# A change to a kernel

A Trainium2 kernel in raw Bass. Each change is traced through the code before it is run; then its result is given, and at the end why.

## The inputs

From the reference program:

~~~python
D_MODEL = 1024
BATCH = 1
SEQ = 1024
DEPTH = 1
GLA_HEADS = 4
GLA_DV = D_MODEL // GLA_HEADS
GLA_DK = GLA_DV // 2
GLA_RANK = 16
GLA_TAU = 16.0
GLA_CHUNK = 64
SWA_HD = 64
SWA_HEADS = D_MODEL // SWA_HD
SWA_KV_HEADS = 2
SWA_WINDOW = 128
ROPE_DIM = SWA_HD // 4
ROPE_THETA = 500000.0
D_FF = 2816
CONV_W = 3
N_BRANCH = 2
LN_EPS = 1e-5
RMS_EPS = 1e-6
ALPHA = (2.0 * DEPTH) ** 0.25
BETA = (8.0 * DEPTH) ** -0.25
N_MOD = 6
SPLITS = (
    GLA_HEADS * GLA_DK,
    GLA_HEADS * GLA_DK,
    GLA_HEADS * GLA_DV,
    GLA_HEADS * GLA_DV,
    GLA_RANK,
    SWA_HEADS * SWA_HD,
    SWA_KV_HEADS * SWA_HD,
    SWA_KV_HEADS * SWA_HD,
    N_BRANCH * D_MODEL,
)
D_IN = sum(SPLITS)
SPLIT_POINTS = tuple(int(v) for v in np.cumsum(SPLITS)[:-1])
_first_inputs = first_inputs
_narrow_inputs = first_inputs
DEPTH_2 = 2
GRID_W = 64
CTX_LEN = 256
N_EVEN = (DEPTH_2 + 1) // 2
N_ODD = DEPTH_2 // 2
NORM_EPS = 1e-6
ROPE_BASE = 10000.0
RET_HEADS = 8
RET_HD = 64
RWKV_HEADS = 8
def setup_inputs(seed=0):
    out = dict(first_inputs(seed))
    for name, value in second_inputs(seed + 1).items():
        if name != "x":
            out[name + "_2"] = value
    return out
def setup_inputs(seed=0):
    import zlib
    import numpy as np
    out = dict(_drawn_inputs(seed))
    spreads = {}
    factors = {}
    for name, (base, spread) in spreads.items():
        noise = np.random.default_rng([zlib.crc32(name.encode()), seed]).standard_normal(out[name].shape)
        drawn = base * np.exp(spread * noise) if base else spread * noise
        out[name] = __import__('jax').numpy.asarray(drawn.astype(out[name].dtype))
    for name, factor in factors.items():
        out[name] = (out[name] * factor).astype(out[name].dtype)
    return out
~~~

## The kernel

This version passes the check below. Parts that the changes do not touch are left out, as marked.

~~~python
import math
from collections import namedtuple
from contextlib import ExitStack, contextmanager
import numpy as np
import concourse.bass as bass
from concourse import mybir
F32 = mybir.dt.float32
I32 = mybir.dt.int32
U32 = mybir.dt.uint32
F32R = mybir.dt.float32r
ALU = mybir.AluOpType
ACT = mybir.ActivationFunctionType
AX_X = mybir.AxisListType.X
P = 128
D = 1024
KC = D // P
SEQ = 1024
NT = SEQ // P
CTX = 256
NTC = CTX // P
ALL = CTX + SEQ
# ... lines 22 to 25 left out
DMA = 16
# ... lines 27 to 30 left out
        def sb(label, shape, dt=F32):
            return mem.enter_context(nc.sbuf_tensor(f"{name}_{label}", shape, dt))
        def ps(label, shape=(P, 512), dt=F32):
# ... lines 34 to 124 left out
        acc = [ps(f"acc{i}") for i in range(nb)]
# ... lines 126 to 224 left out
def gemm_units(s, sb, ps, hi, lo, w, strips, plan):
# ... lines 226 to 230 left out
    acc = [ps(f"g_acc{i}") for i in range(2)]
# ... lines 232 to 235 left out
    first = [min(u for u in range(units) if plan[u].strip == st) for st in range(len(strips))] + [units]
    def ahead(u):
# ... lines 238 to 296 left out
def norm_stage(nc, name, ident, src, row0, ntiles, hT, tok0, norm=None, scale=None, shift=None, weight=None,
               res=None, gate=None, alpha=1.0, affine=None, keep=None, final=None, res_row0=0):
    eps2 = 1e-5 if norm == "ln" else 1e-6
    with stage(nc, name, "rows_in", "x_even", "x_odd", "r_even", "r_odd", "gated", "x_free", "chain", "xn", "turned", "ps_free", "var", "std", "kept_even", "kept_odd", "cols") as (block, s, sb, ps):
# ... lines 301 to 311 left out
        acc = [ps(f"acc{i}") for i in range(4)]
# ... lines 313 to 317 left out
        def _(act):
# ... lines 319 to 330 left out
            with act.Fori(0, ntiles // 2) as i:
                for par in range(2):
# ... lines 333 to 335 left out
                    if norm and final is None:
                        act.wait_ge(s.turned, 2 * i + par + 1)
                        for k in range(KC):
                            bank = 2 * par + k // 4
                            op = act.activation(hT[:, k, bass.ds(i * (2 * P) + (tok0 + par * P), P)],
                                                acc[bank][:, (k % 4) * P:(k % 4 + 1) * P], ACT.Identity,
                                                scale=cols[:, 0, k:k + 1], bias=cols[:, 1, k:k + 1])
# ... lines 343 to 451 left out
GH, GDK, GDV, CH = 4, 128, 256, 64
# ... lines 453 to 455 left out
def project_stage(nc, name, ident, parts, w, tiles, kinds, hi=None, lo=None, gates=None, alpha=1.0, affine=None, norm="rms", final=None):
# ... lines 457 to 462 left out
    with stage(nc, name, "const", "cols", "w_even", "w_odd", "w_hi", "w_lo", "x_even", "x_odd", "silu", "gated", "turned", "y_hi", "y_lo", "mm", "r_out", "r_free",
# ... lines 464 to 484 left out
        acc = [[ps(f"acc{i}{j}") for j in range(2)] for i in range(2)]
# ... lines 486 to 590 left out
        def _(act):
# ... lines 592 to 608 left out
            def step(what, t):
# ... lines 610 to 629 left out
                if what == "back" and hi is not None:
# ... lines 631 to 636 left out
                    for k in range(KC):
                        act.activation(h[:, k, :], pb[k // 4][:, (k % 4) * P:(k % 4 + 1) * P], ACT.Identity,
                                       scale=cols[:, m, 0, k:k + 1], bias=cols[:, m, 1, k:k + 1])
# ... lines 640 to 646 left out
        def _(dve):
# ... lines 648 to 684 left out
            def step(what, t):
# ... lines 686 to 695 left out
                if what == "norm":
# ... lines 697 to 709 left out
                    if t:
                        if hi is not None:
                            dve.wait_ge(s.back, t)
# ... lines 713 to 719 left out
                if what == "back" and hi is not None:
                    dve.wait_ge(s.h_hi, t + 1)
                    dve.tensor_tensor(lo[:, :, rows(tiles[t].row)], h[:], hi[:, :, rows(tiles[t].row)], ALU.subtract).then_inc(s.h_lo, 1)
# ... lines 723 to 732 left out
def gla_stage(nc, ident, P1, w_lr, b_lr, norm_g, t_prefix, t_suffix, t_causal, YB, Y1):
    with stage(nc, "gla", "const", "init", "x_even", "x_odd", "lrT", "lrT_c", "z", "abs", "ln1", "g", "turned", "gsum", "dmid",
# ... lines 735 to 870 left out
        def _(act):
# ... lines 872 to 881 left out
            def body(t, par, more):
# ... lines 883 to 887 left out
                act.activation(e_dn[:], dmid[:], ACT.Exp, scale=-1.0).then_inc(s.e_mid, 1)
# ... lines 889 to 916 left out
        def _(dve):
# ... lines 918 to 924 left out
            def decay(t):
                dve.wait_ge(s.ln1, t + 1)
                dve.scalar_tensor_tensor(g[:], pz[:], 0.0, za[:], ALU.min, ALU.subtract).then_inc(s.g, 1)
            def body(t, par, more=True):
# ... lines 929 to 934 left out
                dve.tensor_tensor(dmid[:], cum, mid[:].broadcast_to([P, 2 * GH, CH]), ALU.subtract).then_inc(s.dmid, 1)
                dve.wait_ge(s.turned, t + 1)
                scale = float(GDK) ** -0.5
# ... lines 938 to 986 left out
NEG = -1.0e30
ROPE_F = 8
# ... lines 989 to 994 left out
def swa_tables():
# ... lines 996 to 999 left out
    first = np.concatenate([np.full((P, P), NEG), cur], 1).astype(np.float32)
    freq = (500000.0 ** (-(np.arange(0, 16, 2, dtype=np.float32) / 16))).astype(np.float32)
    return mask, first, np.tile(freq, NT)[None, :]
# ... lines 1003 to 1026 left out
def in_stage(nc, ident, src, shift_scale, w_in, P1, pos, sinks, t_mask, t_first, t_freq, YB, conds, mods):
    with stage(nc, "g_in", "cond", "silu", "rows_in", "cols_T", "cols", "in_even", "in_odd", "var", "std", "xn", "in_T", "h", "h_hi", "h_lo",
# ... lines 1029 to 1039 left out
        ang = sb("ang", [P, NT, ROPE_F])
        turns = sb("turns", [P, NT, ROPE_F])
        arg = sb("arg", [P, 2, NT, 1, ROPE_F])
# ... lines 1043 to 1240 left out
        def _(act):
# ... lines 1242 to 1284 left out
            def unit(u):
# ... lines 1286 to 1288 left out
                if u == SWA_FROM - 2:
                    act.wait_ge(s.arg, 1)
                    act.activation(cs[:], arg[:], ACT.Sin).then_inc(s.table, 1)
                gemm.split_hi(act, gemm.ahead(u))
                gemm.evacuate_act(act, u)
            def first(t):
# ... lines 1295 to 1300 left out
        def _(dve):
# ... lines 1302 to 1318 left out
            def turn_in(t):
# ... lines 1320 to 1327 left out
                dve.tensor_tensor(lo[:, :, rows(t * P)], h, hi[:, :, rows(t * P)], ALU.subtract).then_inc(s.h_lo, 1)
# ... lines 1329 to 1355 left out
            def angles():
# ... lines 1357 to 1363 left out
                dve.sem_inc(s.arg, 1)
# ... lines 1365 to 1433 left out
            def first(t):
# ... lines 1435 to 1441 left out
def ffn_up_stage(nc, ident, hi, lo, w_up, conv_w, conv_b, fT):
    with stage(nc, "up", "taps_in", "taps_T", "taps", "w_in", "hi_done", "lo_done", "mm", "act_c", "conv", "gelu", "ps_free") as (block, s, sb, ps):
# ... lines 1444 to 1449 left out
        acc = [[ps(f"acc{i}{j}", [P, SEQ]) for j in range(2)] for i in range(2)]
# ... lines 1451 to 1489 left out
        def _(act):
# ... lines 1491 to 1496 left out
            def convolve(j, par):
                for side in range(2):
# ... lines 1499 to 1501 left out
                    act.activation(cv[:, side], acc[par][side][:], ACT.Identity, scale=taps[:, 2, col], bias=taps[:, 3, col]).then_inc(s.act_c, 1)
# ... lines 1503 to 1507 left out
        def _(dve):
# ... lines 1509 to 1514 left out
            def split_lo(j, par):
                dve.wait_ge(s.hi_done, j + 1)
                dve.tensor_tensor(w_lo[:, par], w_buf[:], w_hi[:, par], ALU.subtract).then_inc(s.lo_done, 1)
# ... lines 1518 to 1531 left out
U_RQ, U_RV, U_RZ, U_WZ, U_SHIFT, SHIFT_W, EVEN_IN = 0, 1024, 1536, 2048, 2560, 1792, 4352
HN, HD = 8, 64
BWD_ORDER = [1, 0] + list(range(NTA - 1, NTC - 1, -1))
def retention_tables():
# ... lines 1536 to 1538 left out
    ang = np.concatenate([(t // 64).astype(np.float32)[:, None] * inv, (t % 64).astype(np.float32)[:, None] * inv], -1).astype(np.float32)
# ... lines 1540 to 1548 left out
def retention_stage(nc, ident, U2, decay, t_rope, t_dist, t_qpos, t_kpos, YB2):
    with stage(nc, "ret", "const", "init", "dec", "exps", "dmat", "in0", "in1", "in2", "in3", "in4", "ropes_even", "ropes_odd", "rope_free", "k_dec", "kv",
# ... lines 1551 to 1585 left out
        def ahead(eng, front, back):
# ... lines 1587 to 1600 left out
        def _(sp):
# ... lines 1602 to 1614 left out
            def load_z(i, par):
                sp.dma_start(z[:, par], U2[rows(i * (2 * P) + par * P), U_RZ:U_WZ]).then_inc((s.z_even, s.z_odd)[par], DMA)
# ... lines 1617 to 1652 left out
        def _(pe):
# ... lines 1654 to 1680 left out
            def output(t, par):
# ... lines 1682 to 1686 left out
                for b in range(4):
                    pair = po[:, 2 * b:2 * b + 2, :].rearrange("p h d -> p (h d)")
# ... lines 1689 to 1697 left out
        def _(act):
# ... lines 1699 to 1701 left out
            act.wait_ge(s.dec, 1)
# ... lines 1703 to 1729 left out
        def _(dve):
# ... lines 1731 to 1739 left out
            dve.sem_inc(s.dec, 1)
# ... lines 1741 to 1820 left out
            ahead(dve, decays, norm_gate)
def shift_tables():
    at = np.arange(P)
    shift = 0.5 * (np.abs(at[:, None] - at[None, :]) == 1) - np.eye(P)
    ends = np.zeros((2, 3, P), np.float32)
# ... lines 1826 to 1834 stand in the diff
    def share(slot, slots, pieces):
        return range(slot * pieces // slots, (slot + 1) * pieces // slots) if 0 <= slot < slots else ()
# ... lines 1837 to 1849 stand in the diff
            yield "slot", SLOTS * t
            yield "okk", t
            yield "lora_end", t
            yield "lora_out", t
            if more:
                yield "shift", t + 1
            yield "slot", SLOTS * t + 1
            yield "bonus", t
            if more:
                yield "shift_out", t + 1
                yield "mix", t + 1
            yield "slot", SLOTS * t + 2
            if more:
                yield "low", t + 1
                yield "lora", t + 1
            yield "dirs", t
            yield "slot", SLOTS * t + 3
            yield "dots", t
        yield "spec_out", UNITS - 1
    def in_order(part):
        for what, n in order():
# ... lines 1871 to 1890 stand in the diff
        ends2 = sb("ends2", [2, 3, P])
        diff = sb("diff", [P, SHIFT_W])
        mu_r = sb("mu_r", [P, SHIFT_W])
        rowsb = {n: sb(n, [P, 512]) for n in ("kkr", "kar", "rkr")}
        b_rows = sb("b_rows", [P, 2, 2, 512])
# ... lines 1896 to 1899 left out
        td = sb("td", [P, 2, P])
        tT = sb("tT", [P, 2, P])
        sg = sb("sg", [P, 2, 2, 512])
        okk = sb("okk", [P, 2, 512])
        od = sb("od", [P, 2, 2, 3, 512])
# ... lines 1905 to 1924 stand in the diff
            def load_x(t):
                par = t % 2
                if t >= 2:
                    sp.wait_ge(s.k_done, t - 1)
                    sp.wait_ge((s.rv_even, s.rv_odd)[par], t // 2 * (2 * DMA))
                sp.dma_start(x[:, par], U2p[t * P + 1:(t + 1) * P + 1, U_SHIFT:EVEN_IN]).then_inc((s.x_even, s.x_odd)[par], DMA)
            def load_outside(t):
                if t:
                    sp.wait_ge(s.ring, 8 * (t - 1) + 4)
                for n, row in enumerate((t * P, (t + 1) * P + 1)):
                    sp.dma_start(outside[n:n + 1], U2p[row:row + 1, U_SHIFT:EVEN_IN]).then_inc(s.outside, DMA)
            def store_rv(t):
                par, tile = t % 2, slice(t * P, (t + 1) * P)
                sp.wait_ge(s.mixed, t + 1)
                sp.dma_start(PC[tile, 0:512], x[:, par, 0:512]).then_inc((s.rv_even, s.rv_odd)[par], DMA)
# ... lines 1940 to 1955 stand in the diff
                if what == "front":
                    load_x(0)
                    load_outside(0)
                    sp.dma_start(shift[:], t_shift).then_inc(s.front, DMA)
                    sp.dma_start(ends2[:], t_ends2).then_inc(s.front, DMA)
                    sp.dma_start(mu_r[:], mu.partition_broadcast(P)).then_inc(s.front, DMA)
                    load_x(1)
                    for dst, src in ((rowsb["kkr"], kk_w), (rowsb["kar"], ka), (rowsb["rkr"], rk)):
                        sp.dma_start(dst[:], src.partition_broadcast(P)).then_inc(s.const, DMA)
                    sp.dma_start(lw[:, 0], w2.rearrange("d r n -> (d r) n")).then_inc(s.const, DMA)
                    sp.dma_start(lw[:, 1], a2.rearrange("d r n -> (d r) n")).then_inc(s.const, DMA)
                    load_dec(0)
                    for d in range(2):
                        sp.dma_start(b_rows[:, 0, d], w0[d].partition_broadcast(P)).then_inc(s.const, DMA)
                        sp.dma_start(b_rows[:, 1, d], a0[d].partition_broadcast(P)).then_inc(s.const, DMA)
                    load_dec(1)
                if what == "mix":
                    if t + 1 < NTA:
                        load_outside(t + 1)
# ... lines 1975 to 1984 stand in the diff
                if what == "spec_out" and t % 4 == 3 and t // 4 + 2 < FCH:
                    load_w(t // 4 + 2)
            in_order(part)
            sp.wait_ge(s.rv_even, NTA // 2 * 2 * DMA)
            sp.wait_ge(s.rv_odd, NTA // 2 * 2 * DMA)
        @block.gpsimd
        def _(pool):
# ... lines 1992 to 1998 stand in the diff
                    pool.wait_ge(s.k_done, t + 1)
                    tile, done = slice(t * P, (t + 1) * P), (s.stored_even, s.stored_odd)[par]
# ... lines 2001 to 2010 stand in the diff
                    pool.dma_start(KS[o, fr * P:(fr + 1) * P, n * 2 * HYW:(n + 1) * 2 * HYW], so[:, par].rearrange("p a c -> p (a c)")).then_inc((s.ks_even, s.ks_odd)[par], DMA)
            in_order(part)
# ... lines 2013 to 2020 stand in the diff
                if what == "sine":
                    wt, src = ((w1s, feats[0:33]), (w2s, hid))[t]
                    if t == 0:
                        pe.wait_ge(s.f_const, 4 * DMA)
                    else:
                        pe.wait_ge(s.sine, 1)
                    for hf in range(2):
# ... lines 2028 to 2050 stand in the diff
                    for n in range(2):
                        op = pe.transpose(pt[:, n, :], td[:, n, :], ident[:])
                    op.then_inc(s.turned, 1)
                if what == "shift":
                    if t == 0:
                        pe.wait_ge(s.front, 3 * DMA)
                    pe.wait_ge((s.x_even, s.x_odd)[t % 2], (t // 2 + 1) * DMA)
                    pe.wait_ge(s.outside, (t + 1) * (2 * DMA))
                    kind = 1 if t == NTC - 1 else 2 if t == NTC else 0
                    for n, (c, e) in enumerate(PARTS):
                        use = 8 * t + n
                        if use >= 3:
                            pe.wait_ge(s.freed, use - 2)
                        bank = ring[use % 3][:, 0:e - c]
                        pe.matmul(bank, shift[:], x[:, t % 2, c:e], start=True, stop=False)
                        pe.matmul(bank, ends2[:, kind], outside[:, c:e], start=False, stop=True).then_inc(s.ring, 1)
                if what in ("lora", "lora_end"):
                    if t == 0:
                        pe.wait_ge(s.const, 9 * DMA)
                    pe.wait_ge(s.tT, t + 1)
                    for n, d in ((0, 0), (0, 1), (1, 0)) if what == "lora" else ((1, 1),):
                        use, half = 8 * t + 4 + 2 * n + d, slice(d * 64, (d + 1) * 64)
                        pe.wait_ge(s.freed, use - 2)
                        pe.matmul(ring[use % 3][:], tT[half, n, :], lw[half, n, :], start=True, stop=True).then_inc(s.ring, 1)
            in_order(part)
        @block.scalar
        def _(act):
            for n, v in enumerate((b1, f1, b2, f2)):
                act.dma_start(cols[:, n:n + 1], v.rearrange("(p a) -> p a", a=1), allow_slow_non_contiguous=True).then_inc(s.f_cols, DMA)
            def part(what, t):
                par = t % 2
                if what == "sine":
                    act.wait_ge(s.arg, t + 1)
                    act.activation(hid, arg, ACT.Sin).then_inc(s.sine, 1)
                if what == "low":
                    act.wait_ge(s.mixed, t + 1)
                    if t:
                        act.wait_ge(s.turned, t)
                    act.activation(td[:, 0, :], x[:, par, 1536:1664], ACT.Tanh)
                    act.activation(td[:, 1, :], x[:, par, 1664:1792], ACT.Copy)
                    act.drain()
                    act.sem_inc(s.tanh, 1)
                    if t:
                        act.wait_ge(s.ring, 8 * t)
                    act.wait_ge(s.turned, t + 1)
                    act.activation(tT[:], pt[:], ACT.Copy).then_inc(s.tT, 1)
                if what == "norm":
                    act.wait_ge(s.norm_sq, t + 1)
                    act.activation(ss[:], ss[:], ACT.Sqrt).then_inc(s.root, 1)
                if what == "lora_out":
                    act.wait_ge(s.lora_b, t + 1)
                    act.activation(sg[:], sg[:], ACT.Sigmoid).then_inc(s.sig, 1)
                if what == "spec_out":
                    act.wait_ge(s.s_mm, t + 1)
                    if t >= 2:
                        act.wait_ge(s.s_out, t - 1)
                    act.activation(odd[:, par], acc[:, 2 * par + 1], ACT.Copy).then_inc(s.odd_out, 1)
            in_order(part)
        @block.vector
        def _(dve):
            kf = kk[:].rearrange("p h d -> p (h d)")
# ... lines 2112 to 2122 stand in the diff
                    halves = lambda v: v.rearrange("p (a c) -> p a c", a=2)
                    dve.tensor_scalar(halves(ang), acc[0:64, 0:2], cols[:, 2 * t:2 * t + 1], cols[:, 2 * t + 1:2 * t + 2], ALU.add, ALU.mult)
                    dve.drain()
                    reduced_sine(dve, arg, ang, turns, 0.0)
                    dve.sem_inc(s.arg, 1)
                if what == "shift_out":
                    if t == 0:
                        dve.wait_ge(s.front, 3 * DMA)
                    for n, (c, e) in enumerate(PARTS):
                        use = 8 * t + n
                        dve.wait_ge(s.ring, use + 1)
                        dve.tensor_tensor(diff[:, c:e], ring[use % 3][:, 0:e - c], mu_r[:, c:e], ALU.mult).then_inc(s.freed, 1)
# ... lines 2135 to 2155 left out
                if what == "lora_out":
                    for n in range(2):
                        for d in range(2):
                            use = 8 * t + 4 + 2 * n + d
                            dve.wait_ge(s.ring, use + 1)
                            dve.tensor_tensor(sg[:, n, d], ring[use % 3][:], b_rows[:, n, d], ALU.add).then_inc(s.freed, 1)
# ... lines 2162 to 2165 left out
                if what == "dirs":
# ... lines 2167 to 2171 left out
                    for d in range(2):
                        dve.scalar_tensor_tensor(sg[:, 1, d], sg[:, 1, d], 1.0, rowsb["kar"][:], ALU.subtract, ALU.mult)
# ... lines 2174 to 2176 left out
                    dve.drain()
                if what == "dots":
                    dve.tensor_tensor(kf, od[:, par, 0, 1], od[:, par, 1, 1], ALU.add)
                    dve.drain()
                    dve.tensor_tensor(kk[:], kk[:], sq[:], ALU.mult)
# ... lines 2182 to 2207 stand in the diff
                        dve.wait_ge((s.ks_even, s.ks_odd)[par], t // 2 * DMA)
                    dve.tensor_tensor(so[:, par, 0], acc[:, 2 * par], odd[:, par], ALU.add)
                    dve.tensor_tensor(so[:, par, 1], acc[:, 2 * par], odd[:, par], ALU.subtract)
                    dve.drain()
                    dve.sem_inc(s.s_out, 1)
            in_order(part)
# ... lines 2214 to 2225 left out
        before = (j < t) if d == 0 else (j > t)
# ... lines 2227 to 2241 left out
def rwkv_stage(nc, ident, PC, PD, t_sums, t_ends, t_pairs, t_level, t_eye16, AD, TD, RW):
# ... lines 2243 to 2263 left out
    def tokens(i, d):
# ... lines 2265 to 2269 left out
    with stage(nc, "rwkv", "const", "init", "in_f", "in_b", "v_f", "v_b", "gsum", "exps", "late", "ew", "turned0", "turned1", "turned_out", "cleared", "amat", "a_out", "mc",
# ... lines 2271 to 2294 left out
        T = sb("T", [P, HN, HD])
# ... lines 2296 to 2313 left out
        def _(sp):
# ... lines 2315 to 2319 left out
            def part(what, n, i, d):
                if what == "load_in":
                    tile = tokens(i, d)
                    wait(sp, s.gsum, (n - 1) * 3)
                    wait(sp, s.ew, n)
                    wait(sp, s.late, n - 1)
                    done = (s.in_f, s.in_b)[d]
                    sp.dma_start(xd[:, d].rearrange("p a n -> p (a n)"), PD[d, tile, :]).then_inc(done, DMA)
                    sp.dma_start(xr[:], PC[tile, 0:512]).then_inc(done, DMA)
                    sp.dma_start(xk[:], PC[tile, 1024:1536]).then_inc(done, DMA)
                    if n == 0:
                        sp.wait_ge(s.init, 1)
                        for k in range(2):
                            for c in range(2):
                                for g, rs in enumerate(halves):
                                    sp.dma_start(half(TD[c][k], g), T0[rs, k]).then_inc(s.zeroed, DMA)
                        sp.wait_ge(s.zeroed, 8 * DMA)
                if what == "load_v":
                    wait(sp, s.m_mm, n - 3)
                    wait(sp, s.o_mm, n - 3)
                    sp.dma_start(v[:, n % 4], PC[tokens(i, d), 512:1024]).then_inc((s.v_f, s.v_b)[d], DMA)
                if what == "tri_out":
                    sp.wait_ge(s.a_out, n * HN + HN)
                    wait(sp, (s.dg_f, s.dg_b)[d], i * DMA)
                    for g, rs in enumerate(halves):
                        sp.dma_start(half(AD[d], g), A[rs, n % 4, :, 0, rs]).then_inc((s.a_st_f, s.a_st_b)[d], DMA)
                if what == "tri_in":
                    sp.wait_ge((s.a_st_f, s.a_st_b)[d], (i + 1) * (2 * DMA))
                    wait(sp, s.solved, n - 1)
                    wait(sp, s.flipped, n - 1)
                    sp.dma_start(dg[:, d], blocks(AD[d])).then_inc((s.dg_f, s.dg_b)[d], DMA)
                if what == "inv_out":
                    wait(sp, (s.t_in_f, s.t_in_b)[d], i * (4 * DMA))
                    sp.wait_ge(s.solved, n + 1)
                    sp.dma_start(blocks(TD[d][0]), inv[:, d, 0]).then_inc((s.t_st_f, s.t_st_b)[d], DMA)
                    sp.wait_ge(s.flipped, n + 1)
                    sp.dma_start(blocks(TD[d][1]), inv[:, d, 1]).then_inc((s.t_st_f, s.t_st_b)[d], DMA)
                if what == "inv_in":
                    sp.wait_ge((s.t_st_f, s.t_st_b)[d], (i + 1) * (2 * DMA))
                    if n >= 2:
                        sp.wait_ge(s.tt_out, (n - 2) * (NL - 1) + 1)
                    for k, dst in enumerate((T0, TT0)):
                        for g, rs in enumerate(halves):
                            sp.dma_start(dst[rs, d], half(TD[d][k], g)).then_inc((s.t_in_f, s.t_in_b)[d], DMA)
            in_order(part)
        @block.gpsimd
        def _(pool):
# ... lines 2367 to 2370 left out
            def part(what, n, i, d):
                if what == "late_keys":
                    pool.wait_ge((s.in_f, s.in_b)[d], (i + 1) * (3 * DMA))
                    pool.wait_ge(s.exps, 2 * n + 2)
                    wait(pool, s.m_mm, n - 3)
                    pool.tensor_tensor(lat[:, n % 4, 0], xd[:, d, 2], ex[:, 3], ALU.mult)
                    pool.tensor_tensor(lat[:, n % 4, 1], xd[:, d, 1], ex[:, 3], ALU.mult)
                    pool.drain()
                    pool.sem_inc(s.late, 1)
                if what == "out_out":
                    pool.wait_ge(s.o_out, n + 1)
                    pool.dma_start(RW[d, tokens(i, d), :], O[:, d]).then_inc((s.stored_f, s.stored_b)[d], DMA)
# ... lines 2383 to 2386 left out
        def _(pe):
            pe.wait_ge(s.const, 5 * DMA)
            def part(what, n, i, d):
# ... lines 2390 to 2402 left out
                if what in ("turn0", "turn1"):
                    first, turned = (0, s.turned0) if what == "turn0" else (2, s.turned1)
# ... lines 2405 to 2490 left out
        def _(act):
            act.wait_ge(s.init, 1)
            def part(what, n, i, d):
# ... lines 2494 to 2558 left out
        def _(dve):
# ... lines 2560 to 2577 left out
            def part(what, n, i, d):
# ... lines 2579 to 2635 left out
def rwkv_out_stage(nc, RW, PC, U2, ln_w, ln_b, YB2):
    with stage(nc, "rwo", "const", "x_even", "x_odd", "bonus", "y_done", "center", "sq", "var", "std", "silu", "stored_even", "stored_odd") as (block, s, sb, ps):
# ... lines 2638 to 2649 left out
        def _(sp):
            sp.dma_start(w_r[:], ln_w.partition_broadcast(P)).then_inc(s.const, DMA)
            sp.dma_start(b_r[:], ln_b.partition_broadcast(P)).then_inc(s.const, DMA)
            def load(i, par):
# ... lines 2654 to 2659 left out
                sp.dma_start(v[:, par].rearrange("p h d -> p (h d)"), PC[t, 512:1024]).then_inc(done, DMA)
                sp.dma_start(dot[:, par, :, 0], PC[t, 1536:1536 + HN]).then_inc(done, DMA)
# ... lines 2662 to 2703 left out
        def _(dve):
            dve.wait_ge(s.const, 2 * DMA)
            with dve.Fori(0, NTA // 2) as i:
                for par in range(2):
# ... lines 2708 to 2717 left out
                    dve.tensor_tensor(h0, h0, mean[:].broadcast_to([P, HN, HD]), ALU.subtract).then_inc(s.center, 1)
# ... lines 2719 to 2736 left out
HYW = 512
NFREQ = SEQ
HALF = NFREQ // 2
FCH = HALF // P
GRID_C, GRID_R = 64, 16
WIN_R, WIN_C = 8, 16
def hyena_tables():
# ... lines 2744 to 2746 left out
    ang = (np.float32(2.0 * math.pi / SEQ) * np.arange(SEQ, dtype=np.float32)[:, None] * bands[None]).astype(np.float32)
    feats = np.concatenate([t, np.cos(ang), -np.sin(ang)], -1).astype(np.float32).T.copy()
# ... lines 2749 to 2751 left out
    both = np.stack([np.cos(th), np.sin(th)], 1).astype(np.float32)
    both = both.reshape(NT // 2, P, 2, 2, FCH, P)
# ... lines 2754 to 2757 left out
    before, behind = np.ones((P, NT), np.float32), np.ones((P, NT), np.float32)
    before[0, 0] = 0.0
# ... lines 2760 to 2913 left out
def conv_stage(nc, name, t_fwd, t_inv, zin, KS, gate, bias, ZO):
    with stage(nc, name, "z_in", "b_in", "f_even", "f_odd", "k_even", "k_odd", "fwd_mm", "odd_out", "read", "prod", "mixed", "i_even", "i_odd",
# ... lines 2916 to 2920 left out
        odd = sb("odd", [P, 2, HYW])
        zz = sb("zz", [P, 2, 2, HYW])
# ... lines 2923 to 2927 left out
        acc = [[[ps(f"acc{i}{n}{r}") for r in range(2)] for n in range(2)] for i in range(2)]
        yac = acc[0][0]
        @block.sync
        def _(sp):
# ... lines 2932 to 2934 left out
            for f in range(FCH):
                if f >= 2:
                    sp.wait_ge(s.fwd_mm, (f - 1) * 2)
                sp.dma_start(w[:, f % 2], t_fwd[f]).then_inc((s.f_even, s.f_odd)[f % 2], DMA)
                if f >= 2:
                    sp.wait_ge(s.prod, f - 1)
                sp.dma_start(ks[:, f % 2].rearrange("p n a c -> p (n a c)"), KS[f * P:(f + 1) * P, :]).then_inc((s.k_even, s.k_odd)[f % 2], DMA)
# ... lines 2942 to 2990 left out
        def _(act):
            for f in range(FCH):
                for n in range(2):
# ... lines 2994 to 2996 left out
                    act.activation(odd[:, n], acc[f % 2][n][1][:], ACT.Copy).then_inc(s.odd_out, 1)
        @block.vector
        def _(dve):
            for f in range(FCH):
                par = f % 2
                for n in range(2):
                    dve.wait_ge(s.odd_out, 2 * f + n + 1)
# ... lines 3004 to 3015 left out
                first, second = prod[:, par, 0], prod[:, par, 1]
# ... lines 3017 to 3044 left out
def na_stage(nc, ident, U3, KV3, BIAS, NA):
# ... lines 3046 to 3051 left out
    with stage(nc, "na", "init", "k_in", "q_in", "v_in", "b_in", "turned", "qk_out", "q_bd", "s_mm", "s_done", "neg_max", "probs",
# ... lines 3053 to 3090 left out
        def _(sp):
# ... lines 3092 to 3100 left out
            sp.dma_start(vl[:, NT:2 * NT - 1], U3[GRID_C:SEQ - GRID_C, O_NV:O_NZ].rearrange("(t p) c -> p t c", p=P)).then_inc(s.v_in, DMA)
# ... lines 3102 to 3109 left out
        def _(pe):
# ... lines 3111 to 3124 left out
            def step(u, par, at):
                if active(at, 0):
# ... lines 3127 to 3132 left out
                    pe.matmul(pS[par][:, WK:NK], qbd[:, par], kT[:, bass.ds(col, CTX)], start=True, stop=True).then_inc(s.s_mm, 1)
# ... lines 3134 to 3180 left out
        def _(dve):
# ... lines 3182 to 3194 left out
            def step(u, par, at):
                if active(at, 0):
                    _, _, off = place(u)
                    if at is None or u + 1 < NU:
                        if at != 0:
                            dve.wait_ge(s.s_mm, u)
                        spread(u + 1, 1 - par)
                    dve.wait_ge(s.s_mm, u + 1)
# ... lines 3203 to 3225 left out
def tables():
    prefix, suffix, causal = gla_tables()
    mask, first, freq = swa_tables()
    rope, dist, q_pos, k_pos = retention_tables()
    shift, ends2 = shift_tables()
    sums, ends, pairs, level, eye16 = rwkv_tables()
    feats, decay, fwd, inv = hyena_tables()
# ... lines 3233 to 3258 left out
def program(nc, T):
    def scratch(name, *shape):
        return nc.dram_tensor(name, shape, F32, kind="Internal").ap()
# ... lines 3262 to 3265 left out
    U2p = scratch("U2p", ALL + 2, EVEN_IN)
    U2 = U2p[1:ALL + 1, :]
    YB2 = scratch("YB2", ALL, D)
    PC, PD = scratch("PC", ALL, 3 * 512 + HN), scratch("PD", 2, ALL, 3 * 512)
    RW = scratch("RW", 2, ALL, 512)
    AD = [scratch(f"AD{d}", HN * NB * (BASE * HD + BASE)) for d in range(2)]
    TD = [[scratch(f"TD{d}{k}", HN * NB * (BASE * HD + BASE)) for k in range(2)] for d in range(2)]
    H1 = scratch("H1", SEQ, D)
    U3p = scratch("U3p", SEQ + 2, ODD_IN)
# ... lines 3275 to 3281 stand in the diff
    part1 = lambda n: mod1[0, n * D:(n + 1) * D]
    part2 = lambda layer, who, n: mod2[layer, who, n * D:(n + 1) * D]
    with nc.sbuf_tensor("ident", [P, P], F32) as ident:
        start_stage(nc, ident, T["t_eye"], (U2p, U3p))
        ada_stage(nc, [([T["c"][0]], T["w_ada"][0][:, 0:2 * D], T["b_ada"][0][0:2 * D], mod1[:, 0:2 * D])])
        rest = [((0,), T["w_ada"][0][:, c:c + MOD_W], T["b_ada"][0][c:c + MOD_W], mod1[:, c:c + MOD_W]) for c in range(2 * D, 6 * D, MOD_W)]
        rest += [((1, 2), T["ada_w_2"][n][:, c:c + MOD_W], T["ada_b_2"][n][c:c + MOD_W], mod2[n][:, c:c + MOD_W]) for n in range(2) for c in range(0, 3 * D, MOD_W)]
        in_stage(nc, ident, x, mod1[0, 0:2 * D], T["w_in"][0], P1, T["positions"][0], T["swa_sinks"][0], T["t_mask"], T["t_first"], T["t_freq"], YB,
# ... lines 3290 to 3292 left out
        with ExitStack() as behind:
# ... lines 3294 to 3298 left out
            gemm_stage(nc, "g_down", fT, None, FC, NT, T["w_down"][0], D1, width=256)
        with split_pair(nc, "h3", ALL) as (hi, lo):
          with nc.sbuf_tensor("h3T", [P, KC, ALL], F32) as hT:
            norm_stage(nc, "n3", ident, X1, 0, NT, hT, CTX, norm="rms", scale=part2(0, 0, 1), shift=part2(0, 0, 0), weight=T["norm_w_2"][0],
                       res=D1, gate=part1(5), alpha=ALPHA, affine=(T["ln2_g"][0], T["ln2_b"][0]), keep=X2)
            norm_stage(nc, "n3c", ident, ctx, 0, NTC, hT, 0, norm="rms", scale=part2(0, 1, 1), shift=part2(0, 1, 0), weight=T["norm_w_2"][0])
            split_stage(nc, "h3s", hT, hi, lo, KC)
          gemm_stage(nc, "g_even", hi, lo, KC, NTA, T["even_w_in_2"][0], U2, width=384)
# ... lines 3307 to 3313 stand in the diff
          project_stage(nc, "proj2", ident, [YB2], T["even_w_out_2"][0],
                        [Tile(t * P, tile(ctx, t), 1, None) for t in range(NTC)] + [Tile(CTX + t * P, tile(X2, t), 0, tile(H1, t)) for t in range(NT)],
                        [Kind(part2(0, who, 2), part2(1, who, 1), part2(1, who, 0), T["norm_w_2"][1]) for who in range(2)], hi, lo)
          odd_stage(nc, ident, hi, lo, T["odd_w_in_2"][0], U3, U3p, KV3, T["hy_conv_w_2"][0], T["hy_conv_b_2"][0], T["t_edges_seq"], VX,
                    T["na_rpb_2"][0], T["t_hot"], BIAS)
        for order, (zin, zout) in enumerate(((VX[:, 0:HYW], Z1), (Z1, Z2))):
            conv_stage(nc, f"conv{order}", T["t_fwd"], T["t_inv"], zin, KS[order], VX[:, (order + 1) * HYW:(order + 2) * HYW], T["hy_bias_2"][0, order], zout)
# ... lines 3321 to 3323 left out
def kernel(**inputs):
# ... lines 3325 to 3327 left out
    arrays, T = {}, {}
    for name, a in list(inputs.items()) + list(tables().items()):
        a = np.ascontiguousarray(a)
        arrays[f"in_{name}"] = a
        T[name] = nc.dram_tensor(f"in_{name}", a.shape, mybir.dt.from_np(a.dtype), kind="ExternalInput").ap()
    T["out"] = nc.dram_tensor("out_y", (1, SEQ, D), F32, kind="ExternalOutput").ap()
# ... lines 3334 to 3336 left out
~~~

## The check

Each version is built for the chip and then run in the instruction-level simulator with its race detector on. The run must end, and the outputs must be finite and agree with the reference within bounds. A version can fail by a data race, a semaphore race, a deadlock, NaN or inf, wrong values, a read of memory that it has not written, or a refusal by the build. The simulator fills memory that was never written with NaN and refuses most reads of bytes that still belong to an earlier tile.

## Change 1, to the kernel above

~~~diff
--- before.py
+++ after.py
@@ -1826,9 +1826,9 @@
     ends[0, 0:2, 0] = 0.5
     ends[1, (0, 2), P - 1] = 0.5
     return shift.astype(np.float32), ends
-def rwkv_prep_stage(nc, ident, U2p, mu, w0, w2, a0, a2, kk_w, ka, rk, t_shift, t_ends2, PC, PD, t_feats, t_decay, w1, b1, f1, w2h, b2, f2, w3, FS, t_fwd, KS):
+def rwkv_prep_stage(nc, ident, U2p, mu, w0, w2, a0, a2, kk_w, ka, rk, t_shift, t_ends2, PC, PD, t_feats, t_decay, w1, b1, f1, w2h, b2, f2, w3, t_fwd, KS):
     SLOTS = 4
-    FILTER_SLOTS, SPEC_FROM = 3 * SLOTS, 4 * SLOTS + 1
+    FILTER_SLOTS, SPEC_FROM = 6, 7
     UNITS = 2 * FCH * 2
     SPEC_SLOTS = NTA * SLOTS - SPEC_FROM
     PARTS = ((0, 512), (512, 1024), (1024, 1536), (1536, SHIFT_W))
@@ -1837,13 +1837,15 @@
     def order():
         yield "front", 0
         yield "sine", 0
-        yield "sine", 1
-        yield "filter", 0
         yield "shift", 0
+        yield "shift_end", 0
         yield "shift_out", 0
         yield "mix", 0
+        yield "sine", 1
         yield "low", 0
         yield "lora", 0
+        yield "pair", 0
+        yield "filter", 0
         for t in range(NTA):
             more = t + 1 < NTA
             yield "norm", t
@@ -1856,6 +1858,7 @@
             yield "slot", SLOTS * t + 1
             yield "bonus", t
             if more:
+                yield "shift_end", t + 1
                 yield "shift_out", t + 1
                 yield "mix", t + 1
             yield "slot", SLOTS * t + 2
@@ -1871,20 +1874,18 @@
             if what != "slot":
                 part(what, n)
                 continue
-            for k in share(n, FILTER_SLOTS, 2 * NT):
-                part("sum" if k % 2 else "scale", k // 2)
-                if k % 2 == 0 and k // 2 + 1 < NT:
-                    part("filter", k // 2 + 1)
-            if n == FILTER_SLOTS:
-                part("load_z", 0)
+            for k in share(n, FILTER_SLOTS, NT):
+                part("scale", k)
+                if k + 1 < NT:
+                    part("filter", k + 1)
             for k in share(n - SPEC_FROM, SPEC_SLOTS, UNITS):
                 if k:
                     part("spec_out", k - 1)
                 part("spec", k)
     with stage(nc, "prep", "front", "const", "x_even", "x_odd", "outside", "mixed", "norm_sq", "root", "tanh", "turned", "tT",
                "ring", "freed", "lora_b", "sig", "k_done", "rv_even", "rv_odd", "stored_even", "stored_odd",
-               "f_const", "f_cols", "h_mm", "arg", "sine", "dec_even", "dec_odd", "w3_mm", "scaled", "f_done", "fs0", "fs1",
-               "z0_in", "z1_in", "w_even", "w_odd", "s_mm", "odd_out", "s_out", "ks_even", "ks_odd") as (block, s, sb, ps):
+               "f_const", "f_cols", "h_mm", "arg", "sine", "dec_even", "dec_odd", "paired", "first", "w3_mm", "scaled",
+               "w_even", "w_odd", "s_mm", "odd_out", "s_out", "ks_even", "ks_odd") as (block, s, sb, ps):
         x = sb("x", [P, 2, SHIFT_W])
         outside = sb("outside", [2, SHIFT_W])
         shift = sb("shift", [P, P])
@@ -1905,20 +1906,18 @@
         dots = sb("dots", [P, 2, HN])
         pt = ps("pt", [P, 2, P])
         ring = [ps(f"ring{n}") for n in range(3)]
-        z = sb("z", [P, 2, 8 * SEQ])
-        feats, ang, turns, arg, hid = (z[0:64, 0, n * SEQ:(n + 1) * SEQ] for n in range(5))
-        w3s = z[0:64, 0, 5 * SEQ:7 * SEQ]
-        dec = z[:, 0, 7 * SEQ:8 * SEQ].rearrange("p (b c) -> p b c", b=2)
-        zz = z[:].rearrange("p o (r t a c) -> p o r t a c", r=2, t=NT // 2, a=2)
+        z = sb("z", [P, 2, 2, NT // 2, 2, HYW])
+        ws = sb("ws", [P, 6 * SEQ])
+        feats, ang, turns, arg, hid = (ws[0:64, n * SEQ:(n + 1) * SEQ] for n in range(5))
+        w3p = ws[0:64, SEQ:3 * SEQ]
+        dec = ws[:, 5 * SEQ:6 * SEQ].rearrange("p (b c) -> p b c", b=2)
+        w = ws[:, 0:4 * SEQ].rearrange("p (b k n q) -> p b k n q", b=2, k=NT, n=2)
+        so = ws[:, 4 * SEQ:6 * SEQ].rearrange("p (b a c) -> p b a c", b=2, a=2)
+        w3s = sb("w3s", [64, 2 * SEQ])
         w1s = sb("w1s", [33, 64])
         w2s = sb("w2s", [64, 64])
         cols = sb("cols", [64, 4])
-        first = sb("first", [P, 1])
-        f = sb("f", [P, 4, HYW])
-        fo = sb("fo", [P, 4, HYW])
-        w = sb("w", [P, 2, NT, 2, P])
         odd = sb("odd", [P, 2, HYW])
-        so = sb("so", [P, 2, 2, HYW])
         acc = ps("acc", [P, 4, HYW])
         @block.sync
         def _(sp):
@@ -1940,16 +1939,12 @@
                 sp.dma_start(PC[tile, 512:1024], x[:, par, 1024:1536]).then_inc((s.rv_even, s.rv_odd)[par], DMA)
             def load_dec(k):
                 if k >= 2:
-                    sp.wait_ge(s.scaled, k - 1)
-                sp.dma_start(dec[:, k % 2], t_decay[k * P:(k + 1) * P, :]).then_inc((s.dec_even, s.dec_odd)[k % 2], DMA)
-            def load_z(o):
-                sp.wait_ge((s.fs0, s.fs1)[o], NT * DMA)
-                if o == 0:
-                    sp.wait_ge(s.scaled, NT)
-                for r in range(2):
-                    sp.dma_start(zz[:, o, r], FS[o].rearrange("(t p r) (a c) -> r p t a c", p=P, r=2, a=2)[r]).then_inc((s.z0_in, s.z1_in)[o], DMA)
+                    sp.wait_ge(s.scaled, 4 * (k - 1))
+                sp.dma_start(dec[:, k % 2], t_decay.rearrange("(t p r) c -> t r p c", p=P, r=2)[k // 2, k % 2]).then_inc((s.dec_even, s.dec_odd)[k % 2], DMA)
             def load_w(c):
-                if c >= 2:
+                if c < 2:
+                    sp.wait_ge(s.scaled, 4 * NT)
+                else:
                     sp.wait_ge(s.s_mm, 4 * (c - 1))
                 sp.dma_start(w[:, c % 2], t_fwd[c]).then_inc((s.w_even, s.w_odd)[c % 2], DMA)
             def part(what, t):
@@ -1975,10 +1970,8 @@
                     store_rv(t)
                 if what == "scale" and t + 2 < NT:
                     load_dec(t + 2)
-                if what == "load_z":
+                if what == "scale" and t == NT - 1:
                     load_w(0)
-                    load_z(0)
-                    load_z(1)
                     load_w(1)
                 if what == "dots" and t + 2 < NTA:
                     load_x(t + 2)
@@ -1992,7 +1985,7 @@
             pool.dma_start(feats[0:33], t_feats).then_inc(s.f_const, DMA)
             pool.dma_start(w1s[:], w1).then_inc(s.f_const, DMA)
             pool.dma_start(w2s[:], w2h).then_inc(s.f_const, DMA)
-            pool.dma_start(w3s, w3).then_inc(s.f_const, DMA)
+            pool.dma_start(w3s[:], w3).then_inc(s.f_const, DMA)
             def part(what, t):
                 par = t % 2
                 if what == "dots":
@@ -2001,10 +1994,6 @@
                     pool.dma_start(PC[tile, 1024:1536], okk[:, par]).then_inc(done, DMA)
                     pool.dma_start(PC[tile, 1536:], dots[:, par]).then_inc(done, DMA)
                     pool.dma_start(PD[:, tile, :].rearrange("d p n -> p d n"), od[:, par].rearrange("p d a n -> p d (a n)")).then_inc(done, DMA)
-                if what == "sum":
-                    pool.wait_ge(s.f_done, t + 1)
-                    for n in range(2):
-                        pool.dma_start(FS[n, t * P:(t + 1) * P, :], fo[:, 2 * n:2 * n + 2].rearrange("p a c -> p (a c)")).then_inc((s.fs0, s.fs1)[n], DMA)
                 if what == "spec_out":
                     pool.wait_ge(s.s_out, t + 1)
                     fr, o, n = t // 4, t // 2 % 2, t % 2
@@ -2013,8 +2002,6 @@
             for par in range(2):
                 pool.wait_ge((s.stored_even, s.stored_odd)[par], NTA // 2 * (3 * DMA))
                 pool.wait_ge((s.ks_even, s.ks_odd)[par], UNITS // 2 * DMA)
-            pool.wait_ge(s.fs0, NT * DMA)
-            pool.wait_ge(s.fs1, NT * DMA)
         @block.tensor
         def _(pe):
             def part(what, t):
@@ -2028,37 +2015,37 @@
                         op = pe.matmul(acc[0:64, hf], wt[:], src[:, hf * HYW:(hf + 1) * HYW], start=True, stop=True)
                     op.then_inc(s.h_mm, 1)
                 if what == "filter":
-                    pe.wait_ge(s.sine, 2)
-                    if t:
-                        pe.wait_ge(s.scaled, t)
+                    pe.wait_ge(s.paired, 1)
+                    tokens = hid.rearrange("p (t q r) -> p t r q", q=P, r=2)[:, t // 2, t % 2]
                     for n in range(4):
-                        op = pe.matmul(acc[:, n], hid[:, t * P:(t + 1) * P], w3s[:, n * HYW:(n + 1) * HYW], start=True, stop=True)
-                    op.then_inc(s.w3_mm, 1)
+                        if t:
+                            pe.wait_ge(s.scaled, 4 * (t - 1) + n + 1)
+                        pe.matmul(acc[:, n], tokens, w3p[:, n * HYW:(n + 1) * HYW], start=True, stop=True).then_inc(s.w3_mm, 1)
                 if what == "spec":
                     c, o, n = t // 4, t // 2 % 2, t % 2
-                    pe.wait_ge((s.z0_in, s.z1_in)[o], 2 * DMA)
                     pe.wait_ge((s.w_even, s.w_odd)[c % 2], (c // 2 + 1) * DMA)
                     if t >= 2:
                         pe.wait_ge(s.s_out, t - 1)
                     else:
-                        pe.wait_ge(s.scaled, NT)
+                        pe.wait_ge(s.scaled, 4 * NT)
+                        pe.wait_ge(s.first, 1)
                     for r in range(2):
                         for k in range(NT // 2):
-                            op = pe.matmul(acc[:, 2 * n + r], w[:, c % 2, r * (NT // 2) + k, n, :], zz[:, o, r, k, n, :], start=k == 0, stop=k == NT // 2 - 1)
+                            op = pe.matmul(acc[:, 2 * n + r], w[:, c % 2, r * (NT // 2) + k, n, :], z[:, o, r, k, n, :], start=k == 0, stop=k == NT // 2 - 1)
                     op.then_inc(s.s_mm, 1)
                 if what == "low":
                     pe.wait_ge(s.tanh, t + 1)
                     for n in range(2):
                         op = pe.transpose(pt[:, n, :], td[:, n, :], ident[:])
                     op.then_inc(s.turned, 1)
-                if what == "shift":
+                if what in ("shift", "shift_end"):
                     if t == 0:
                         pe.wait_ge(s.front, 3 * DMA)
                     pe.wait_ge((s.x_even, s.x_odd)[t % 2], (t // 2 + 1) * DMA)
                     pe.wait_ge(s.outside, (t + 1) * (2 * DMA))
                     kind = 1 if t == NTC - 1 else 2 if t == NTC else 0
-                    for n, (c, e) in enumerate(PARTS):
-                        use = 8 * t + n
+                    for n in range(3) if what == "shift" else (3,):
+                        use, (c, e) = 8 * t + n, PARTS[n]
                         if use >= 3:
                             pe.wait_ge(s.freed, use - 2)
                         bank = ring[use % 3][:, 0:e - c]
@@ -2112,11 +2099,6 @@
             def part(what, t):
                 par = t % 2
                 r, k = x[:, par, 0:512], x[:, par, 512:1024]
-                if what == "front":
-                    dve.memset(first[:], 1.0)
-                    dve.drain()
-                    dve.memset(first[0:1, :], 0.0)
-                    dve.drain()
                 if what == "sine":
                     dve.wait_ge(s.f_cols, 4 * DMA)
                     dve.wait_ge(s.h_mm, t + 1)
@@ -2182,26 +2164,30 @@
                     dve.drain()
                     dve.tensor_reduce(dots[:, par], kk[:], AX_X, ALU.add).then_inc(s.k_done, 1)
                     dve.drain()
+                if what == "pair":
+                    dve.wait_ge(s.f_const, 4 * DMA)
+                    dve.wait_ge(s.sine, 2)
+                    for o in range(2):
+                        ahead, back = (w3s[:, (2 * o + n) * HYW:(2 * o + n + 1) * HYW] for n in range(2))
+                        dve.tensor_tensor(w3p[:, 2 * o * HYW:(2 * o + 1) * HYW], ahead, back, ALU.add)
+                        dve.tensor_tensor(w3p[:, (2 * o + 1) * HYW:(2 * o + 2) * HYW], ahead, back, ALU.subtract)
+                    dve.drain()
+                    dve.sem_inc(s.paired, 1)
                 if what == "scale":
                     dve.wait_ge((s.dec_even, s.dec_odd)[par], (t // 2 + 1) * DMA)
-                    dve.wait_ge(s.w3_mm, t + 1)
                     for n in range(4):
-                        dve.tensor_tensor(f[:, n], acc[:, n], dec[:, par], ALU.mult)
-                    dve.drain()
-                    dve.sem_inc(s.scaled, 1)
+                        dve.wait_ge(s.w3_mm, 4 * t + n + 1)
+                        dve.tensor_tensor(z[:, n // 2, t % 2, t // 2, n % 2], acc[:, n], dec[:, par], ALU.mult).then_inc(s.scaled, 1)
                     if t == 0:
-                        for n in (1, 3):
-                            dve.tensor_scalar(f[:, n], f[:, n], first[:, 0:1], None, ALU.mult)
                         dve.drain()
-                if what == "sum":
-                    if t:
-                        dve.wait_ge(s.fs0, t * DMA)
-                        dve.wait_ge(s.fs1, t * DMA)
-                    for n in range(2):
-                        dve.tensor_tensor(fo[:, 2 * n], f[:, 2 * n], f[:, 2 * n + 1], ALU.add)
-                        dve.tensor_tensor(fo[:, 2 * n + 1], f[:, 2 * n], f[:, 2 * n + 1], ALU.subtract)
-                    dve.drain()
-                    dve.sem_inc(s.f_done, 1)
+                        for o in range(2):
+                            both = z[0:1, o, 0, 0]
+                            dve.tensor_tensor(odd[0:1, o], both[:, 0], both[:, 1], ALU.add)
+                            dve.drain()
+                            for n in range(2):
+                                dve.tensor_scalar(both[:, n], odd[0:1, o], 0.5, None, ALU.mult)
+                        dve.drain()
+                        dve.sem_inc(s.first, 1)
                 if what == "spec_out":
                     dve.wait_ge(s.odd_out, t + 1)
                     if t >= 2:
@@ -3275,7 +3261,7 @@
     U3 = U3p[1:SEQ + 1, :]
     KV3 = scratch("KV3", CTX, 1024)
     VX = scratch("VX", SEQ, 3 * HYW)
-    FS, KS = scratch("FS", 2, SEQ, 2 * HYW), scratch("KS", 2, HALF, 4 * HYW)
+    KS = scratch("KS", 2, HALF, 4 * HYW)
     Z1, Z2, NA = (scratch(n, SEQ, HYW) for n in ("Z1", "Z2", "NA"))
     BIAS = scratch("BIAS", HN * (2 * WIN_R - 1), GRID_C * GRID_C)
     x, ctx = T["x"][0], T["ctx_2"][0]
@@ -3307,7 +3293,7 @@
         retention_stage(nc, ident, U2, T["ret_decay_2"][0], T["t_rope"], T["t_dist"], T["t_qpos"], T["t_kpos"], YB2)
         rwkv_prep_stage(nc, ident, U2p, T["rw_mu_2"][0], T["rw_w0_2"][0], T["rw_w2_2"][0], T["rw_a0_2"][0], T["rw_a2_2"][0], T["rw_kk_2"][0],
                         T["rw_ka_2"][0], T["rw_rk_2"][0].rearrange("h d -> (h d)"), T["t_shift"], T["t_ends2"], PC, PD, T["t_feats"], T["t_decay"], T["hy_w1_2"][0], T["hy_b1_2"][0], T["hy_f1_2"][0], T["hy_w2_2"][0],
-                        T["hy_b2_2"][0], T["hy_f2_2"][0], T["hy_w3_2"][0], FS, T["t_fwd"], KS)
+                        T["hy_b2_2"][0], T["hy_f2_2"][0], T["hy_w3_2"][0], T["t_fwd"], KS)
         rwkv_stage(nc, ident, PC, PD, T["t_sums"], T["t_ends"], T["t_pairs"], T["t_level"], T["t_eye16"], AD, TD, RW)
         rwkv_out_stage(nc, RW, PC, U2, T["rw_ln_w_2"][0], T["rw_ln_b_2"][0], YB2)
         with split_pair(nc, "h4", ALL) as (hi, lo):
~~~

### Trace

1. The hunks in order.
   - Signature: `FS` goes; `FILTER_SLOTS, SPEC_FROM = 6, 7`.
   - `order()`: "sine" 1 moves behind "mix" 0. "shift" splits into "shift" and "shift_end"; "pair" is new; "sum" and "load_z" go.
   - Semaphores: `paired` and `first` are added; `f_done, fs0, fs1, z0_in, z1_in` go.
   - Buffers: `z` stands alone. `ws` holds feats, ang, turns, arg, hid, dec, and over them `w3p`, `w` and `so`. `w3s` is separate; `f`, `fo` and the tile `first` go.
   - SP: `load_dec` takes strided rows, `load_w` has a new wait, `load_z` goes.
   - Pool: the FS stores and their final waits go.
   - PE: filter counts per bank; spec reads `z`; shift is split.
   - DVE: "front" and "sum" go, "pair" comes, scale writes `z` and fixes token 0.
   - `program`: `FS` leaves the scratch line and the call.

2. Space. Old: z 65536 + f 8192 + fo 8192 + w 16384 + so 8192 bytes per partition. New: z 2*2*4*2*512*4 = 65536, ws 24576, w3s 8192. The total shrinks. PSUM stays at pt 1, ring 3, acc 4 = 8 banks.

3. Map of `ws` in columns: feats 0-1023, ang 1024-2047, turns 2048-3071, arg 3072-4095, hid 4096-5119, dec 5120-6143. `w3p` is 1024-3071 (ang and turns); `w` is 0-4095 (2*8*2*128 = 4096); `so` is 4096-6143 (hid and dec).

4. Can "pair" overwrite ang or turns while they are needed? The pair waits `dve.wait_ge(s.sine, 2)`, so ACT has produced hid from arg, and arg lies outside w3p. Printed uses of ang and turns are DVE's own, before `s.arg` reached 2. Its input w3s is covered by `dve.wait_ge(s.f_const, 4 * DMA)`. Drain, then `sem_inc(s.paired, 1)`: the PE read of w3p is ordered, and so is hid, through ACT, DVE, PE.

5. Can `load_w(0)` or `load_w(1)` land on live w3p? Both do `sp.wait_ge(s.scaled, 4 * NT)`, 32. The 32nd scale waited `w3_mm` 32, so every filter matmul has finished. Feats was read by the "sine" 0 matmul and arg by ACT, both before paired. Closed by that wait.

6. Does `so` collide with hid or dec? The first so write is spec_out 0 on DVE. DVE has by then waited `w3_mm` 32 (hid reads complete) and each dec load. The last dec load, k=7, was waited by scale 7, and dec is read only by DVE's earlier scale. SP issues no dec load after 7, since `t + 2 < NT` stops at t=5.

7. dec reuse: k=2 waits scaled 4, which is all four banks of tile 0; k=7 waits 24, tile 5 done. Each parity semaphore has one load in flight, because the earlier was awaited by the scale whose increments are waited for.

8. Token layout. The old z read FS as "(t p r)", token t*256+2p+r at r, t. Filter tile t now takes `[:, t // 2, t % 2]` of "(t q r)": tile 3 holds tokens 256+2q+1. The dec load takes the same rows with k//2, k%2. The scale writes `z[:, n // 2, t % 2, t // 2, n % 2]`, and spec reads `z[:, o, r, k, n, :]`. These agree. The stationary hid slice has 64 partitions with step 2; w3p also starts at partition 0.

9. Values. f[2o] and f[2o+1] were hid·w3 halves times one dec; sum and difference are linear in w3, so pair gives the same up to rounding. At token 0 the old code zeroed the second half, so sum = difference = ahead. Now both are (sum+difference)/2 = ahead, at partition 0 of r=0, k=0, which is token 0. A drain precedes the read of z, another stands between the add into `odd` and the two scalings, and `s.first` follows a final drain.

10. Does ACT's later write of `odd` race with that use? ACT spec_out 0 waits `s_mm` 1, and PE spec 0 waited `s.first` 1. Ordered.

11. PSUM banks. Filter tile t bank n waits `scaled` 4(t-1)+n+1, exactly the read of that bank one tile earlier: t=1, n=0 waits 1; t=7, n=3 waits 28. Filter 0 has no scaled wait; sine 1's acc read by DVE precedes pair on DVE and paired covers it. Specs 0 and 1 wait scaled 32. The Trainium skill says two engines on one bank and quadrant collide; PE and DVE are never unguarded on the same bank here.

12. Deadlock, prologue. PE: sine 0, shift 0 with uses 0-2 without waits, then shift_end use 3 waits freed 1. DVE does sine 0 (h_mm 1 present), then shift_out 0 frees it. PE sine 1 waits `s.sine` 1, given by ACT sine 0; low 0 waits tanh, which ACT reaches after sine 1, which waits DVE's arg 2 after mix 0. Lora uses 4-6 wait freed 2-4, all given by shift_out 0. No cycle.

13. Deadlock, loop. Slot shares of 8 over 6: {0},{1},{2,3},{4},{5},{6,7}. Slots 2 and 5 hold two scales, so DVE scale 3 needs filter 3 of that same slot; is PE held before it? At slot 5, PE has passed shift 2, uses 16-18, waiting freed 14-16, all from lora_out 1, which DVE does before that slot. Use 19 waits freed 17, given by shift_out 2 after slot 5, and that matmul is now in "shift_end", also after it. So the split removes the cycle that two per slot would have made. At slot 2, PE has passed shift_end 1 and DVE shift_out 1.

14. SP in slot 2: load_dec(4) waits scaled 12, load_dec(5) waits 16; both follow from DVE with dec 2 and 3 loaded at slots 0 and 1. Slot 5: load_w waits 32, which needs dec 6 and 7, issued at scales 4 and 5. The x tile 2 load is at dots 0 and outside 2 at mix 1, earlier. Spec share: 16 units over 33 slots, at most one each; spec 0 comes at slot 7+2=9 or so, after load_w. Later `load_w(2)` waits s_mm 4, already due.

15. Ring counts. PE order stays shift 3, shift_end 1, lora 3, lora_end 1, so `use` equals the running count, and `load_outside` still waits for all four at 8(t-1)+4.

16. Removed waits: those for FS and z loads go with their transfers. No printed line still names `FS`, `fo`, `fs0` or `z0_in`. scale reads one PSUM and one SBUF input; the new two-input SBUF ops start both at partition 0.

17. Weighing. The riskiest new access is `load_w` and `so` over live `ws` columns, closed by scaled 32 and `w3_mm` 32. Unprinted DVE lines (mix, bonus) see no new order relative to shift_out. No fault was found; a pass is forecast.

Verdict before the run: it passes the check (chance of passing: 88 in 100).

### Result

The version passed the check.

## Why change 1 passed

A near version deadlocked:

~~~text
DeadlockException: Deadlock detected!
simulate(): machine quiescent with 22 timeline(s) still parked — deadlock:
  core 0 I-16719: parked on SemWait { wait: SyncWait { sync_type: semaphore, id: 130, ant_name: Some("prep_scaled"), wait_mode: sem_ge_imm, wait_value: Some(32), wait_reg: None }, receive_overhead_ns: 0 }
  core 0 I-16805: parked on SemWait { wait: SyncWait { sync_type: semaphore, id: 115, ant_name: Some("prep_k_done"), wait_mode: sem_ge_imm, wait_value: Some(2), wait_reg: None }, receive_overhead_ns: 8 }
[cut]
~~~

From that version to this one:

~~~diff
--- before.py
+++ after.py
@@ -1839,4 +1839,5 @@
         yield "sine", 0
         yield "shift", 0
+        yield "shift_end", 0
         yield "shift_out", 0
         yield "mix", 0
@@ -1858,4 +1859,5 @@
             yield "bonus", t
             if more:
+                yield "shift_end", t + 1
                 yield "shift_out", t + 1
                 yield "mix", t + 1
@@ -2037,5 +2039,5 @@
                         op = pe.transpose(pt[:, n, :], td[:, n, :], ident[:])
                     op.then_inc(s.turned, 1)
-                if what == "shift":
+                if what in ("shift", "shift_end"):
                     if t == 0:
                         pe.wait_ge(s.front, 3 * DMA)
@@ -2043,6 +2045,6 @@
                     pe.wait_ge(s.outside, (t + 1) * (2 * DMA))
                     kind = 1 if t == NTC - 1 else 2 if t == NTC else 0
-                    for n, (c, e) in enumerate(PARTS):
-                        use = 8 * t + n
+                    for n in range(3) if what == "shift" else (3,):
+                        use, (c, e) = 8 * t + n, PARTS[n]
                         if use >= 3:
                             pe.wait_ge(s.freed, use - 2)
~~~

The place most easily broken is slot 5. `share(n, FILTER_SLOTS, NT)` spreads 8 tiles over 6 slots, so slot 5 holds tiles 6 and 7. There DVE runs scale 6, PE must run filter 7, and DVE then waits `s.w3_mm` 29 for scale 7.

PE reaches slot 5 only after "shift" 2. Its first three parts, uses 16 to 18, wait `s.freed` 14 to 16, all given by lora_out 1. The fourth, use 19, waits 17, which only shift_out 2 gives, and DVE runs that after slot 5. `for n in range(3) if what == "shift" else (3,):` with `yield "shift_end", t + 1` behind the slot moves that wait past filter 7.

The near version ran all four parts in "shift". PE then holds at freed 17 while DVE holds at scale 7, so `prep_scaled` cannot reach 32 and `prep_k_done` cannot reach 2: both parked waits in the message. Those two are likely SP's `load_w` and Pool's "dots" 1; the message names no engine, and the PE and DVE waits are not among its printed lines.

The rule comes from the code: each engine follows `order()`, so a wait must not precede work that its own increment depends on. Slot 1 is safe either way, since filter 1 was issued in slot 0.

On a chip. No chip run of this version is shown, and a pass in the simulator leaves that open.

The trace in hindsight. The forecast was right. Step 13 decided it: it found two scales in slot 5, use 19 waiting `s.freed` 17, and the split that moves this wait behind the slot. The near version's deadlock is the cycle that step described. Step 17 ranked the `ws` overlays as the riskiest access; the near run shows the wait order at slot 5 was the narrower margin. The pass settles, in the simulator, the overlay of `w` and `so`, the strided token order and the token 0 correction. Steps 4 and 17 rested partly on DVE lines left out of the listing, and the pass supports them there.

To carry over. When work is packed more densely into slots of a shared schedule, take each slot that holds two dependent steps and check that no engine's wait placed before the slot needs an increment that another engine gives only after it.
